# A change to a kernel

A Trainium2 kernel in Tile. Each change is traced through the code before it is run; then its result is given, and at the end why.

## The inputs

From the reference program:

~~~python
D_MODEL = 1024
BATCH = 1
SEQ = 1024
DEPTH = 2
DEC_BATCH = 1
DEC_SEQ = 1024
PAST_LEN = 128
GRID_W = 64
D_MIX = D_MODEL
D_POOL = D_MODEL // 4
POOL_GROUPS = 4
POOL_GW = D_POOL // POOL_GROUPS
POOL_WINDOWS = (2, 4, 8, 16)
HEAD_DIM = 64
N_Q_HEADS = (D_MODEL // 2) // HEAD_DIM
N_KV_HEADS = 2
GQA_GROUP = N_Q_HEADS // N_KV_HEADS
D_ATTN = N_Q_HEADS * HEAD_DIM
D_KV = N_KV_HEADS * HEAD_DIM
D_RG = D_MODEL // 4
RG_BLOCKS = 4
RG_BW = D_RG // RG_BLOCKS
CONV_W = 4
RG_C = 8.0
ROPE_THETA = 10000.0
Q_BLOCK = 128
EPS = 1e-6
D_IN = D_POOL + D_ATTN + 2 * D_KV + D_RG + D_MIX
kernel_name = "hymba_pool_gqa_rglru_encoder"
_drawn_inputs = setup_inputs
def setup_inputs(seed: int = 0) -> dict:
    key = jax.random.key(seed)
    ks = jax.random.split(key, 24)
    f32 = jnp.float32
    nrm = lambda k, shape, s: jax.random.normal(k, shape, f32) * s
    u_lam = jax.random.uniform(ks[20], (DEPTH, 2, D_RG), f32, 0.9, 0.999)
    s_lam = u_lam ** (1.0 / RG_C)
    return {
        "x_prompt": nrm(ks[0], (BATCH, SEQ, D_MODEL), 1.0),
        "x_sample": nrm(ks[1], (DEC_BATCH, DEC_SEQ, D_MODEL), 1.0),
        "c_prompt": nrm(ks[2], (BATCH, D_MODEL), 1.0),
        "c_sample": nrm(ks[3], (DEC_BATCH, D_MODEL), 1.0),
        "ada_w": nrm(ks[4], (DEPTH, D_MODEL, 3 * D_MODEL), 0.5 * D_MODEL ** -0.5),
        "ada_b": nrm(ks[5], (DEPTH, 3 * D_MODEL), 0.02),
        "norm_pre": 1.0 + nrm(ks[6], (DEPTH, D_MODEL), 0.05),
        "norm_post": 1.0 + nrm(ks[7], (DEPTH, D_MODEL), 0.05),
        "w_in": nrm(ks[8], (DEPTH, D_MODEL, D_IN), D_MODEL ** -0.5),
        "w_out": nrm(ks[9], (DEPTH, D_MIX, D_MODEL), D_MIX ** -0.5),
        "pool_w": nrm(ks[10], (DEPTH, POOL_GROUPS, POOL_GW, POOL_GW), POOL_GW ** -0.5),
        "pool_scale": 1.0 + nrm(ks[11], (DEPTH, D_POOL), 0.1),
        "q_norm": 1.0 + nrm(ks[12], (DEPTH, HEAD_DIM), 0.05),
        "k_norm": 1.0 + nrm(ks[13], (DEPTH, HEAD_DIM), 0.05),
        "conv_w": nrm(ks[14], (DEPTH, CONV_W, D_RG), CONV_W ** -0.5),
        "conv_b": nrm(ks[15], (DEPTH, D_RG), 0.02),
        "rg_wa": nrm(ks[16], (DEPTH, 2, RG_BLOCKS, RG_BW, RG_BW), RG_BW ** -0.5),
        "rg_ba": nrm(ks[17], (DEPTH, 2, D_RG), 0.02),
        "rg_wx": nrm(ks[18], (DEPTH, 2, RG_BLOCKS, RG_BW, RG_BW), RG_BW ** -0.5),
        "rg_bx": nrm(ks[19], (DEPTH, 2, D_RG), 0.02),
        "rg_lambda": jnp.log(s_lam) - jnp.log1p(-s_lam),
    }
def setup_inputs(seed=0):
    import zlib
    import numpy as np
    out = dict(_drawn_inputs(seed))
    spreads = {}
    factors = {'pool_scale': 4.587,
     'q_norm': 8.0,
     'k_norm': 8.0,
     'rg_ba': 64.0,
     'rg_bx': 33.183,
     'conv_b': 3.135}
    for name, (base, spread) in spreads.items():
        noise = np.random.default_rng([zlib.crc32(name.encode()), seed]).standard_normal(out[name].shape)
        drawn = base * np.exp(spread * noise) if base else spread * noise
        out[name] = __import__('jax').numpy.asarray(drawn.astype(out[name].dtype))
    for name, factor in factors.items():
        out[name] = (out[name] * factor).astype(out[name].dtype)
    return out
~~~

## The kernel

This version passes the check below. Parts that the changes do not touch are left out, as marked.

~~~python
from bisect import insort
from contextlib import ExitStack
import concourse.bass as bass
import concourse.tile as tile
from concourse import mybir
from concourse._compat import with_exitstack
from concourse.masks import make_identity
F32 = mybir.dt.float32
F32R = mybir.dt.float32r
F16 = mybir.dt.float16
I32 = mybir.dt.int32
AF = mybir.ActivationFunctionType
ALU = mybir.AluOpType
AX = mybir.AxisListType
P = 128
D = 1024
T = 1024
NK = D // P
HD = 64
EPS = 1e-6
DEPTH = 2
C_POOL, C_Q, C_K, C_V, C_RG, C_GATE = 0, 256, 768, 896, 1024, 1280
PSHIFT = 9.704060527839234
R_ADAB, R_NPRE, R_NPOST, R_PSC, R_CW, R_CB, R_BA, R_BX, R_LAM = 0, 24, 32, 40, 42, 50, 52, 56, 60
TUNE = [
# ... lines 26 to 44 stand in the diff
LAYER = [
    dict(fly=5, keep=2, wfly=1, wfrom=(0, 0), wrank=95.9, ada=-9.6, akeep=4),
    dict(fly=4, keep=3, wfly=1, wfrom=(1, 0), wrank=136.8, ada=81.4, akeep=7),
]
LAT = {
    "P": dict(P=0.0, A=0.197, D=0.196, G=0.2, S=0.2), "A": dict(P=0.06, A=0.14, D=0.14, G=0.06, S=0.14),
    "D": dict(P=0.2, A=0.17, D=0.13, G=0.155, S=0.15), "G": dict(P=0.13, A=0.075, D=0.06, G=0.06, S=0.1),
    "X": dict.fromkeys("PADGS", 0.1),
}
PARTS = {}
# ... lines 55 to 60 stand in the diff
class Order:
    def __init__(self, pools):
        self.now = 0.0
        self.free_at = dict.fromkeys("PADGSX", 0.0)
        self.ready, self.last, self.home = {}, {}, {}
# ... lines 66 to 71 stand in the diff
    def spawn(self, rank, gen):
        self.live.append([rank, gen, None])
    def eligible(self, n):
        if n is None:
            return 0.0
        eng, on, bufs, keep, cond = n
        if cond is not None and not cond():
            return None
# ... lines 80 to 85 stand in the diff
            if k and p not in self.avail and self.claims[p] < k:
                return None
            if k:
                t = max(t, a[k - 1])
        if "|" in eng:
            t = max(t, min(self.free_at[e] - self.tune[e] for e in eng.split("|")))
        else:
# ... lines 93 to 100 stand in the diff
        while self.live:
            best = None
            for z in self.live:
                t = self.eligible(z[2])
                if t is None:
                    continue
                key = (max(t, self.now), z[0])
                if best is None or key < best[0]:
                    best = (key, z)
            if best is None and not self.tight:
                self.tight = True
                continue
            if best is None:
                raise RuntimeError(f"no stream can go on at {self.now}: {[(z[0], z[1].__name__, z[2][2:4], z[2][4] and z[2][4]()) for z in self.live]}"
                    f" {({p: len(a) for p, a in self.avail.items()}, self.claims, sorted(self.home))}")
            self.tight = False
            (self.now, _), z = best
            try:
                z[2] = next(z[1])
            except StopIteration:
                self.live.remove(z)
# ... lines 122 to 130 stand in the diff
        if port:
            t = self.port(e, t, dur)
            self.held.append((t, t + dur, e))
            if len(self.held) > 80:
# ... lines 135 to 144 stand in the diff
            u = max((b for a, b, w in self.held if w != e and a < t + dur - 0.05 and b > t + 0.02), default=None)
            if u is None:
                return t
            t = u
    def clock(self, t):
# ... lines 150 to 154 left out
    def dma(self, dur, outs, ins, hold, tail, e="S"):
        t = max(self.now, self.free_at[e], self.lanes[self.issued % 8])
        for ap in ins:
            t = max(t, self.there(ap.name, "S"))
        for ap in outs:
            t = max(t, self.last.get(ap.name, 0.0))
        x = max(t + 1.3, self.free_at["X"])
        self.free_at["X"] = x + dur
        self.free_at[e] = max(t + hold, x + dur - (1.8 if hold > 1.0 else 9.0))
        t = x + dur + tail
        self.lanes[self.issued % 8] = t
        self.issued += 1
        for ap in (*ins, *outs):
            self.last[ap.name] = max(self.last.get(ap.name, 0.0), t)
        for ap in outs:
            self.ready.setdefault(ap.name, {})["X"] = t
    def mark(self, name, *tiles):
        self.ready[name] = {}
        for x in tiles:
            for w, t in self.ready[key(x)].items():
                self.ready[name][w] = max(self.ready[name].get(w, 0.0), t)
        return Mark(name)
    def claim(self, name, n, sticky=False):
        self.claims[name] = self.claims.get(name, 0) + n
        if sticky:
            self.sticky.add(name)
    def unclaim(self, name):
        self.claims.pop(name)
    def take(self, pool, tile):
        self.avail.get(pool, self.avail["s"]).pop(0)
        self.home[tile.name] = pool
        if pool not in self.avail:
            self.claims[pool] -= 1
            assert self.claims[pool] >= 0, pool
# ... lines 189 to 194 stand in the diff
                self.claims[pool] += 1
def need(eng="", on=(), cond=None, keep=0, **bufs):
    return eng, on, bufs, keep, cond
def cols(ap):
    n = 1
    for x in ap.shape[1:]:
        n *= x
    return n
@with_exitstack
def tile_hymba_encoder(
    ctx: ExitStack,
    tc: tile.TileContext,
    x_prompt: bass.AP,
    x_sample: bass.AP,
    c_prompt: bass.AP,
    c_sample: bass.AP,
    ada_w: bass.AP,
    ada_b: bass.AP,
    norm_pre: bass.AP,
    norm_post: bass.AP,
    w_in: bass.AP,
    w_out: bass.AP,
    pool_w: bass.AP,
    pool_scale: bass.AP,
    q_norm: bass.AP,
    k_norm: bass.AP,
    conv_w: bass.AP,
    conv_b: bass.AP,
    rg_wa: bass.AP,
    rg_ba: bass.AP,
    rg_wx: bass.AP,
    rg_bx: bass.AP,
    rg_lambda: bass.AP,
    rope_cos: bass.AP,
    rope_sin: bass.AP,
    edge_rcnt: bass.AP,
    y_prompt: bass.AP,
    y_sample: bass.AP,
    nsl: int = 2 * DEPTH,
# ... lines 234 to 250 stand in the diff
        uid[0] += 1
        return f"{s}_{uid[0]}"
    def slot(shape, dt, name, pool="s"):
        return od.take(pool, sp.tile(shape, dt, tag="s", name=nm(name)))
    def half(shape, dt, name):
        return od.take("h", hp_.tile(shape, dt, tag="h", name=nm(name)))
# ... lines 257 to 267 stand in the diff
        if rhs.dtype == F32:
            d = max(4 * n * 0.000417, 0.214) if out.shape[0] == P else 0.26
        else:
            d = {128: 0.0025 + n * 0.000418, 64: 0.0135 + n * 0.000208, 32: 0.02 + n * 0.000095}[out.shape[0]]
        od.op("P", d, [out], [lhsT, rhs])
    def tp(out, in_, idn):
        nc.tensor.transpose(out, in_, idn)
        od.op("P", 0.125 if in_.dtype == F32 else 0.06, [out], [in_])
    table = {}
    def act(out, in_, func, accum=None, scale=None, bias=None):
        kw = {k: v for k, v in (("scale", scale), ("bias", bias), ("accum_out", accum)) if v is not None}
        nc.scalar.activation(out=out, in_=in_, func=func, **kw)
        ptr = [x for x in (scale, bias) if isinstance(x, bass.AP)]
        d = (0.051 if psum(in_) else 0.093) + cols(in_) * 0.000833 + 0.093 * (len(ptr) + (accum is not None))
        if func in (AF.Sqrt, AF.Exp, AF.Tanh) and table.get("t") != (func == AF.Sqrt):
            table["t"] = func == AF.Sqrt
            d += 1.28
        od.op("A", d, [out] + ([accum] if accum is not None else []), [in_] + ptr)
    def fast(*aps):
        return not any(psum(a) for a in aps)
    def tt(out, a, b, op, e="D"):
        eng = {"D": nc.vector, "G": nc.gpsimd}[e]
        eng.tensor_tensor(out=out, in0=a, in1=b, op=op)
        n = cols(out)
# ... lines 292 to 298 stand in the diff
            d = 0.148 + 0.00255 * n
        else:
            d = 0.148 + (0.001665 if b.ap[-1][0] == 0 or len(b.ap) > 2 and any(s == 0 for s, _ in b.ap[1:]) else 0.002105) * n
        od.op(e, d, [out], [a, b], e == "G" or fast(a, b))
    def ts(out, a, s1, s2, op0, op1=None, e="D"):
        eng = {"D": nc.vector, "G": nc.gpsimd}[e]
        if op1 is None:
            eng.tensor_scalar(out=out, in0=a, scalar1=s1, scalar2=None, op0=op0)
# ... lines 307 to 313 stand in the diff
        ptr = [s] if isinstance(s, bass.AP) else []
        od.op("D", 0.07 + 0.06 * len(ptr) + 0.00104 * cols(out), [out], [a, b] + ptr, fast(a, b))
    def copy(out, a):
        nc.vector.tensor_copy(out, a)
        od.op("D", 0.07 + (0.00052 if fast(a) else 0.00104) * cols(out), [out], [a], fast(a) and cols(out) % 2 == 0)
    def red(out, a, op, **kw):
        nc.vector.tensor_reduce(out=out, in_=a, op=op, **{"axis": AX.X, **kw})
        od.op("D", 0.07 + 0.00104 * cols(a), [out], [a])
    def recip(out, a):
        nc.vector.reciprocal(out=out, in_=a)
        od.op("D", 0.07 + 0.0061 * cols(a), [out], [a])
    def scan(out, a, b, op0, op1):
        nc.vector.tensor_tensor_scan(out=out, data0=a, data1=b, initial=0.0, op0=op0, op1=op1)
        od.op("D", 0.07 + 0.00214 * cols(a), [out], [a, b], True)
    def dma(out, in_, e="S"):
        {"S": nc.sync, "A": nc.scalar}[e].dma_start(out=out, in_=in_)
        write, read = (x.space == bass.MemoryType.DRAM for x in (out, in_))
        sb = in_ if write else out
        d = max(0.02, sb.shape[0] * cols(sb) * (2 if sb.dtype == F16 else 4) / 360e3)
        hold, tail = (0.38, 5.9 if cols(sb) == 1 else 0.05) if write else (0.45, 0.95) if read else (0.63, 0.3)
        od.dma(d, [out], [in_], hold, tail, e)
    def dma_t(out, in_):
        nc.sync.dma_start_transpose(out=out, in_=in_)
        od.dma(2.3 * cols(in_) / 2048, [out], [in_], 1.7, 0.6)
    def soonest(*choice):
        def end(c):
            t = max(od.free_at[c[0]], od.now)
            if c[0] in "DG":
                t = od.port(c[0], t, c[1])
            return t + c[1] - (c[2] if len(c) > 2 else od.tune["slack"] if c[0] == "G" else 0.0)
        return min(choice, key=end)[0]
    def sub_any(out, a, b, *slack):
        n = cols(out)
        tt(out, a, b, ALU.subtract, soonest(("D", 0.00104 * n), ("G", 0.0022 * n, *slack)))
    def copy_any(out, a):
        n = cols(out)
        if soonest(("D", 0.00052 * n), ("A", 0.00083 * n + 0.1)) == "D":
            copy(out, a)
        else:
            act(out, a, AF.Copy)
    def mul_any(out, a, s):
        n = cols(out)
        if soonest(("D", 0.00052 * n), ("A", 0.00083 * n + 0.19)) == "D":
            ts(out, a, s, None, ALU.mult)
        else:
            act(out, a, AF.Copy, scale=s)
# ... lines 360 to 374 left out
    ident = cp.tile([P, P], F32, name="ident")
# ... lines 376 to 382 left out
    junk = cp.tile([P, 1024], mybir.dt.bfloat16, name="junk")
# ... lines 384 to 386 left out
    def x_src(n, t):
        return x_in[n % 2][t * P:(t + 1) * P, :] if n < 2 else x_mid[n % 2][t]
# ... lines 389 to 401 left out
        ps = bank("tot")
# ... lines 403 to 408 left out
    G = {}
# ... lines 410 to 428 left out
        ps = bank("prT")
# ... lines 430 to 440 left out
        act(w, az, AF.Exp, scale=-1.0)
# ... lines 442 to 459 left out
    def silu_c():
        yield need("S", h=1, cond=lambda: G.get("adas", 0) >= START["crow"])
        cr = half([16, P], F32, "crow")
# ... lines 463 to 465 left out
        ps = bank("cT")
# ... lines 467 to 472 left out
        act(th, ct, AF.Tanh, scale=0.5)
# ... lines 474 to 482 left out
    def ada_gen(l, groups, rank, keep):
        if ("mod", l) not in G:
            G["mod", l] = cp.tile([P, 24, 2], F32, name=f"mod{l}")
        mod = G["mod", l]
# ... lines 487 to 496 left out
        yield need(cond=lambda: "sc" in G)
        for g in groups:
# ... lines 499 to 509 left out
            row = half([P, 512], F32, "modr")
            act(row, ps, AF.Copy)
            yield need("P", [row])
            pt = ps[:, :8]
            for j in range(4):
                mm(pt[:, 2 * j:2 * j + 2], row[:, j * P:(j + 1) * P], pick, True, True)
            yield need("D", [ps], cond=lambda: l in PT)
            m = mod[:, 4 * g:4 * g + 4, :]
            tt(m, pt.rearrange("p (c s) -> p c s", s=2),
               PT[l][:, R_ADAB + 4 * g:R_ADAB + 4 * g + 4].unsqueeze(2).broadcast_to([P, 4, 2]), ALU.add)
            free(ps, row)
            if g == 3:
                gpre = cp.tile([P, 8, 2], F32, name=f"gpre{l}")
# ... lines 523 to 529 stand in the diff
                for s in range(2):
                    tt(gpo[:, :, s], mod[:, 16:24, s], PT[l][:, R_NPOST:R_NPOST + 8], ALU.mult)
                for s in range(2):
                    yield need("P", [gpo], b=1, h=1)
                    ps = bank("gpT")
                    tp(ps[:8, :P], gpo[:, :, s], ident)
                    yield need("D", [ps])
                    gr = half([8, P], F32, "gpr")
                    copy(gr, ps[:8, :P])
                    yield need("S", [gr])
                    gs = dr.tile([D], F32, name=f"gscr{l}{s}")
# ... lines 541 to 560 stand in the diff
        stt(b2, gpre.rearrange(flat), 1024.0, gpre.rearrange(flat), ALU.mult, ALU.mult)
        tt(c2, shift.rearrange(flat), shift.rearrange(flat), ALU.mult)
        tt(b2, b2, c2, ALU.add)
        red(sq, b2, ALU.add)
        sh = cp.tile([P, 1], F32, name=f"sh{l}")
        yield from scale_gen(sq, sh, 16384.0)
        G["hs", l] = sh
    def tables_gen(n):
        l = n // 2
# ... lines 570 to 576 stand in the diff
        gb = half([P, 2, HD], F32, "gb")
        tabs = {key: slot([P, 2, 8, HD], F32, "tab" + key) for key in "kq"}
        dma(cosb, rope_cos.rearrange("(t p) d -> p t d", p=P))
        dma(sinb, rope_sin.rearrange("(t p) d -> p t d", p=P))
        dma(gb[:, 0, :], q_norm[l].partition_broadcast(P))
        dma(gb[:, 1, :], k_norm[l].partition_broadcast(P))
        yield need("D", [gb])
        mx, r = small(2, "gm"), small(2, "gr")
        red(mx, gb, ALU.max, apply_absolute_value=True)
# ... lines 586 to 588 left out
        for i in range(2):
            ts(gb[:, i, :], gb[:, i, :], r[:, i:i + 1], 1024.0, ALU.mult, ALU.mult)
        sc = cp.tile([P, 1], F32, name=f"qksc{n}")
        ts(sc, mx[:, 0:1], mx[:, 1:2], 0.125 * 2.0 ** -20, ALU.mult, ALU.mult)
        G["qksc", n] = sc
        yield need("G", [cosb, sinb, gb])
        for i, key in ((1, "k"), (0, "q")):
            tab = tabs[key]
            g = gb[:, i, :]
# ... lines 598 to 601 left out
            G["tab" + key, n] = tab
        free(cosb, sinb, gb)
    def rgw_gen(n):
        l = n // 2
# ... lines 606 to 612 stand in the diff
        lo = slot([P, 2, 2, 2, P], F32R, "rglo")
        nc.gpsimd.memset(raw.rearrange("p a b c d -> p (a b c d)"), 0.0)
        od.op("G", 0.9, [raw], [])
        if n == 0:
# ... lines 617 to 619 left out
        for kind, src in enumerate((rg_wa, rg_wx)):
            for z in range(2):
                for h in range(2):
                    dma(raw[64 * h:64 * h + 64, z, kind, :, 64 * h:64 * h + 64],
                        src[l, z].rearrange("(c h) d e -> h d c e", h=2)[h])
        if n % 2 == 0:
            for h in range(2):
                dma(pw[64 * h:64 * h + 64, :, 64 * h:64 * h + 64], pool_w[l].rearrange("(c h) d e -> h d c e", h=2)[h])
        yield need("A", [raw])
        f = "p a b c d -> p (a b c d)"
        copy_any(hi.rearrange(f), raw.rearrange(f))
        yield need("D|G", [hi])
        sub_any(lo.rearrange(f), raw.rearrange(f), f32(hi.rearrange(f)))
        free(raw)
        G["rgw", n] = (hi, lo)
# ... lines 635 to 640 stand in the diff
        def load(j):
            yield need(s=8, cond=lambda: G.get("adas", 0) >= START["x"][j])
            xs = []
            for t in range(4 * j, 4 * j + 4):
                yield need("SX")
                xt = slot([P, D], F32, "xt")
                dma(xt, x_src(0, t))
                xs.append(xt)
            xT[j] = [slot([P, 2, 512], F32, "xT") for _ in range(4)]
            PARTS.update((x.name, 512) for x in xT[j])
            for k in range(NK):
                xT[j, k] = xT[j][k // 2][:, k % 2, :]
            for t in range(4):
                spawn(rank, norm(j, xs, t))
        def norm(j, xs, t):
            ss, rs = small(1, "ss"), small(1, "rs")
            yield need("A", [xs[t]])
            act(junk, xs[t], AF.Square, accum=ss)
            yield need("G", [ss])
            ts(rs, ss, 1.0 / D, EPS, ALU.mult, ALU.add, "G")
            tt(rs, rs, neghalf[:, :1], ALU.pow, "G")
            yield need("D", [rs])
            ts(xs[t], xs[t], rs, None, ALU.mult)
            done[j] = done.get(j, 0) + 1
            if done[j] == 4:
                yield from turn(j, xs)
        def turn(j, xs):
            H[0, j] = od.take("H", hT_.tile([P, 2, NK, 512], F16, tag="H", name=nm("hT")))
            PARTS[H[0, j].name] = 512
            G["hc", 0, j] = True
            for k in range(NK):
                yield need("P", xs, b=1)
                ps = bank("xT")
# ... lines 674 to 682 stand in the diff
                        act(xT[j, k], ps, AF.Identity, scale=g, bias=b)
                else:
                    copy_any(xT[j, k], ps)
                free(ps)
                spawn(rank - 0.1 + 0.01 * k, modulate(j, k))
            free(*xs)
# ... lines 689 to 699 stand in the diff
                    act(hi, x, AF.Identity, scale=g, bias=b)
                yield need("D", [x])
# ... lines 702 to 792 stand in the diff
    WD, WU = {}, {}
    def wsplit_gen(n, c0, ncol, key, rank, keep):
        l, first = n // 2, n % 2 == 0
        kper = 1024 // ncol
        nt = NK // kper
        w = []
        def unscale(s):
            yield need("D", [s], cond=lambda: ("hs", l) in G)
            c = small(1, "c")
            tt(c, s, G["hs", l], ALU.mult)
            u = cp.tile([P, 3], F32, name=nm("wu"))
# ... lines 804 to 806 left out
            WU[(l, *key)] = u
        if first:
            yield need("SX", s=2 * nt, keep=keep)
            raw = [slot([P, kper, ncol], F32, "wraw") for _ in range(nt)]
            w += [slot([P, 2, kper, ncol], F16, "w") for _ in range(nt)]
# ... lines 812 to 824 left out
            for i in range(nt):
                yield from split_any(w[i][:, 0].rearrange(flat), w[i][:, 1].rearrange(flat), raw[i].rearrange(flat), s)
                free(raw[i])
                if n + 1 < nsl:
                    yield need("S", [w[i]])
                    WD[n + 1, key, i] = dr.tile([P, 2, kper, ncol], F16, name=nm("wd"))
# ... lines 831 to 836 left out
        yield need(cond=lambda: (l, *key) in WU)
        def get(k):
            t = w[k // kper]
            return t[:, 0, k % kper, :], t[:, 1, k % kper, :]
        get.tiles = w
        get.u = WU[(l, *key)]
        W[(n, *key)] = get
    VF = {}
    QS, KS, QT, KT = {}, {}, {}, {}
    def rope_gen(n, ps, nh, tab, t0, epsc, done):
# ... lines 847 to 857 left out
        ss, rs = small(8, "qss")[:, :2 * nh], small(8, "qrs")[:, :2 * nh]
        th = "p t (h d) -> p (t h) d"
        red(ss, sq.rearrange(th, d=HD), ALU.add)
# ... lines 861 to 872 left out
        tt(t1.rearrange(th, d=HD), t1.rearrange(th, d=HD), rs.unsqueeze(2).broadcast_to([P, 2 * nh, HD]), ALU.mult,
           soonest(("D", 0.00104 * n_), ("G", 0.0022 * n_)))
        free(sq)
        yield need("", [t1])
        if nh == 4:
            g, j, t4, qs = done("q")
# ... lines 879 to 883 left out
        else:
            for kv in range(2):
                ks = KS[n, kv]
# ... lines 887 to 893 left out
    def qk_transpose(src, out, key):
# ... lines 895 to 904 left out
        pairs = t.rearrange("p (b u) c -> p b u c", u=2)
# ... lines 906 to 908 left out
    def qkv_gen(n, g, rank):
        tk = ("tabk" if g == 0 else "tabq", n)
        yield need(cond=lambda: (n, "qkv", g) in W)
# ... lines 912 to 920 left out
        def rope(ps, tp_):
            j = tp_ // 2
            def done(what):
# ... lines 924 to 928 left out
                if cnt[0] == 4:
                    if g == 0:
                        for kv in range(2):
                            spawn(rank, qk_transpose(KS.pop((n, kv)), KT, (n, kv)))
# ... lines 933 to 935 left out
            if g == 0:
                yield need("A", [ps])
                act(VF[n][:, 2 * tp_:2 * tp_ + 2, :], ps.rearrange("p (t c) -> p t c", t=2)[:, :, P:256], AF.Copy)
            yield need(cond=lambda: tk in G)
            yield from rope_gen(n, ps, 4 if g else 2, G[tk], 2 * tp_, epsc, done)
        for tp_ in range(4):
            j = tp_ // 2
            t4 = (2 * tp_) % 4
            if g and tp_ % 2 == 0:
                yield need(s=1)
                QS[n, g, j] = slot([P, 2, 4, 4, HD], F16, "qs")
            yield need("P", b=1, **h_there(n, (2 * tp_, 2 * tp_ + 1), 0))
            ps = bank("qkv")
            for t in range(2):
                o = ps[:, t * 256:(t + 1) * 256]
                c0 = (t4 + t) * P
                for k in range(NK):
                    if k % 4 == 0 or n == 0 and t == 0:
                        yield need("P", **h_there(n, (2 * tp_, 2 * tp_ + 1), k))
                    hi, lo = hT(n, j, k)
                    whi, wlo = w(k)
                    mm(o, hi[:, c0:c0 + P], whi, k == 0, False)
                    mm(o, hi[:, c0:c0 + P], wlo, False, False)
                    mm(o, lo[:, c0:c0 + P], whi, False, k == NK - 1)
            spawn(rank, rope(ps, tp_))
# ... lines 961 to 963 left out
    def vprep_gen(n):
# ... lines 965 to 967 left out
        mx, m1, e, r = [small(1, "vm") for _ in range(4)]
        red(mx, flat, ALU.max, apply_absolute_value=True)
        yield need("P", [mx], b=1)
        ps = bank("vm")
        tp(ps[:1, :P], mx, ident)
# ... lines 973 to 1003 left out
    def attn_gen(n, rank):
        SUM, TMP, O, DONE = {}, {}, {}, {}
        fly = [0]
        def unit(i, S):
# ... lines 1008 to 1018 left out
            hh = slot([P, 2, 1024], F16, "hh", "u")
# ... lines 1020 to 1088 left out
        yield need(s=nfly + 2, cond=lambda: G.get(("rgc", n)) == 1 and G["side", n] >= TUNE[n]["s0"])
        od.claim("u", nfly + 2, True)
        for i in range(NU):
# ... lines 1092 to 1100 left out
            S = bank2("S")
# ... lines 1102 to 1104 left out
            for f in range(2):
                rows = slice(64 * f, 64 * f + 64)
# ... lines 1107 to 1113 left out
        yield need(cond=lambda: fly[0] == 0)
        od.unclaim("u")
    MIX = {}
    YS = {}
    def chunk_mm(n, w, j, out):
        yield need("P", b=1, **h_there(n, range(4 * j, 4 * j + 4)))
        ps = bank("ch")
        for k in range(NK):
            if k % 2 == 0:
                yield need("P")
            hi, lo = hT(n, j, k)
# ... lines 1125 to 1129 left out
    def gate_gen(n, c, w, rank):
        yield need(s=1)
        sg = slot([P, T], F32, "sg")
        cnt, done = [0], [0]
# ... lines 1134 to 1136 left out
        def tail(j, ps):
# ... lines 1138 to 1144 left out
            v, ss = sg[:, j * 512:(j + 1) * 512], YS[n][:, j, c:c + 1]
# ... lines 1146 to 1165 left out
        yield need(s=4)
# ... lines 1167 to 1227 left out
    def rg_gen(n, cc, w, rank):
        pt = PT[n // 2]
        yield need(s=8, cond=lambda: ("rgw", n) in G)
        G["rgc", n] = cc
        u, xc = slot([P, T], F32, "ru"), slot([P, T], F32, "rxc")
        more = [slot([P, T], F32R, "rxh"), slot([P, T], F32R, "rxl")] + [slot([P, T], F32, "rt") for _ in range(4)]
# ... lines 1234 to 1246 left out
    def rg_tail(n, cc, cw, u, xc, xhi, xlo, *rt):
# ... lines 1248 to 1256 left out
        yield need(cond=lambda: ("rgw", n) in G)
        ghi, glo = G["rgw", n]
        A, TH, E = {}, {}, {}
        for z in range(2):
            zc = 2 * z + cc
            t = {}
            for kind in range(2):
                t[kind] = rt[2 * z + kind]
                for j in range(2):
                    yield need("P", [xhi, xlo, ghi, glo], b=1)
                    ps = bank("rg")
                    xs = slice(j * 512, (j + 1) * 512)
# ... lines 1269 to 1312 left out
        yield need(cond=lambda: (n, "qkv", 0) in W or ("qkvd", n, 0) in G or ("side", n) in G)
# ... lines 1314 to 1320 left out
        yield need(cond=lambda: ("hc", n, 1) in G)
# ... lines 1322 to 1369 left out
        yield need(cond=lambda: G.get(("side", n), 0) >= TUNE[n]["wos"])
# ... lines 1371 to 1394 left out
        yield need(cond=lambda: n in SY)
# ... lines 1396 to 1406 left out
    def wout_gen(n, rank):
        l, s = divmod(n, 2)
        left = {}
        cl = f"d{n}"
# ... lines 1411 to 1417 left out
        def tile_gen(t, S, tiles):
            ts_ = slice(t * P, (t + 1) * P)
# ... lines 1420 to 1432 left out
            ss, rs = small(2, "oss"), small(1, "ors")
# ... lines 1434 to 1437 left out
            o, xt = slot([P, D], F32, "ot", cl), slot([P, D], F32, "xres", cl)
# ... lines 1439 to 1464 left out
        for t in range(8):
            if t in (0, 3, 6):
                yield need(b=2, cond=lambda: t == 0 or G.get(("ot", n)) == 8)
                tiles = [bank("W") for _ in range(2)]
                S = tiles
# ... lines 1470 to 1486 left out
        yield need(cond=lambda: ("qkvd", 0, 1) in G)
        yield from ada_gen(0, (4, 5), START["ada"], START["keep"])
    def ada1_gen():
        yield need(cond=lambda: ("wt", 0) in G)
# ... lines 1491 to 1496 left out
        yield need(cond=lambda: ("sided", n - 1) in G)
        yield from hprep_gen(n, 100 * n + TUNE[n]["h"])
    def qw_gen(n):
# ... lines 1500 to 1503 left out
        keep = TUNE[n]["qkeep"]
# ... lines 1505 to 1507 left out
        yield need(cond=lambda: ("qkvd", n, 0) in G)
# ... lines 1509 to 1511 left out
        yield need(cond=lambda: G.get(("rgc", n)) == 1)
# ... lines 1513 to 1553 left out
def kernel(**inputs):
# ... lines 1555 to 1563 left out
    for name, a in every.items():
        arrays[f"in_{name}_dram"] = a
        args.append(nc.dram_tensor(f"in_{name}_dram", a.shape, _mybir.dt.from_np(a.dtype), kind="ExternalInput").ap())
    for i, (shape, dtype) in enumerate(_OUTS):
        dt = _mybir.dt.from_np(_np.dtype(dtype))
        args.append(nc.dram_tensor(f"out_{i}_dram", shape, dt, kind="ExternalOutput").ap())
# ... lines 1570 to 1573 left out
~~~

## The check

Each version is built for the chip and then run in the instruction-level simulator with its race detector on. The run must end, and the outputs must be finite and agree with the reference within bounds. A version can fail by a data race, a semaphore race, a deadlock, NaN or inf, wrong values, a read of memory that it has not written, or a refusal by the build. The simulator fills memory that was never written with NaN and refuses most reads of bytes that still belong to an earlier tile. Tile gives a tile its slot at its first write; tiles of one tag take their slots in the order in which the code first writes them, while other ready work may be reordered; a deadlock over slots is found when the kernel is built.

## Change 1, to the kernel above

~~~diff
--- before.py
+++ after.py
@@ -26,19 +26,19 @@
     dict(h=-40.6, tab=-88.8, rgw=-14.1, qw=-19.1, q=50.1, main=50.7, v=29.0, rgt=35.7, attn=31.7,
          wprep=39.6, wo=64.7, side=66.9, gate=2.07, ysc=82.0, ysp=74.4, w=-3.2, work=6, ds=3, nfly=7,
          s0=7, pace=(4, 56), wos=8, deep=3, f_major=2, spare=3, qkeep=4, wkeep=4, wokeep=0, slack=1.56,
-         hslack=2.12, margin=0.35, P=0.6, A=0.3, D=0.6, G=1.25, S=1.15, X=2.5),
+         hslack=2.12, nb=4, np=3, margin=0.35, P=0.6, A=0.3, D=0.6, G=1.25, S=1.15, X=2.5),
     dict(h=-68.5, tab=-62.9, rgw=-35.0, qw=-64.1, q=-61.9, main=64.2, v=-177.1, rgt=20.6, attn=-40.2,
          wprep=130.4, wo=39.5, side=65.0, gate=1.4, ysc=41.6, ysp=112.1, w=79.4, work=10, ds=2, nfly=5,
          s0=1, pace=(16, 64), wos=11, deep=3, f_major=7, spare=3, qkeep=5, wkeep=0, wokeep=2, slack=2.9,
-         hslack=3.89, margin=0.05, P=0.44, A=0.525, D=0.525, G=1.0, S=1.61, X=2.75),
+         hslack=3.89, nb=4, np=3, margin=0.05, P=0.44, A=0.525, D=0.525, G=1.0, S=1.61, X=2.75),
     dict(h=-55.4, tab=-67.4, rgw=-39.2, qw=-41.5, q=-16.9, main=29.5, v=29.0, rgt=42.2, attn=-26.1,
          wprep=68, wo=111.4, side=71.5, gate=0.71, ysc=125.6, ysp=98.1, w=96.9, work=10, ds=2, nfly=7,
          s0=4, pace=(14, 42), wos=9, deep=2, f_major=5, spare=4, qkeep=3, wkeep=2, wokeep=2, slack=1.78,
-         hslack=1.74, margin=0.3, P=0.675, A=1.43, D=0.675, G=0.625, S=0.37, X=0.99),
+         hslack=1.74, nb=4, np=3, margin=0.3, P=0.675, A=1.43, D=0.675, G=0.625, S=0.37, X=0.99),
     dict(h=-46.8, tab=-21, rgw=-81.5, qw=-57.6, q=24.2, main=-13.0, v=65.0, rgt=57.1, attn=41.1,
          wprep=140.8, wo=-93.4, side=67.8, gate=1.48, ysc=5.4, ysp=72.8, w=67.8, work=8, ds=3, nfly=4,
          s0=3, pace=(0, 61), wos=12, deep=4, f_major=5, spare=3, qkeep=2, wkeep=0, wokeep=4, slack=2.56,
-         hslack=2.65, margin=0, P=0.71, A=0.69, D=0.69, G=1.53, S=2.1, X=0.18),
+         hslack=2.65, nb=4, np=3, margin=0, P=0.71, A=0.69, D=0.69, G=1.53, S=2.1, X=0.18),
 ]
 START = dict(x=(9, 16), xr=(-52.351018858838174, -15.14021837348157), h=-52.4, qw=-124.6, qw2=-72.5, qwa=9,
              prt=9, crow=6, prow=2, ada=82.2, keep=0)
@@ -55,6 +55,11 @@
 def key(ap):
     step = PARTS.get(ap.name)
     return f"{ap.name}/{ap.offset // step}" if step else ap.name
+def keys(ap):
+    if not ap.name.startswith("psum"):
+        return (key(ap),)
+    c = ap.offset % 4096
+    return [f"psum/{i}" for i in range(c // 512, (c + sum(s * (n - 1) for s, n in list(ap.ap)[1:])) // 512 + 1)]
 class Mark:
     def __init__(self, name):
         self.name = name
@@ -66,6 +71,7 @@
         self.avail = {p: [0.0] * n for p, n in pools.items()}
         self.held, self.lanes, self.issued = [], [0.0] * 8, 0
         self.claims, self.sticky = {}, set()
+        self.banks, self.taken, self.single, self.pairs = [0.0] * 8, [False] * 8, 0, 0
         self.window, self.busy, self.warm = 0, 0.0, False
         self.live, self.tight = [], False
         self.tune = TUNE[0]
@@ -80,6 +86,12 @@
         t = 0.0
         for p, k in bufs.items():
             k = k() if callable(k) else k
+            if p in "bS":
+                u = self.room(p, k)
+                if u is None:
+                    return None
+                t = max(t, u)
+                continue
             a = self.avail.get(p, self.avail["s"])
             if k and len(a) < k + ((0 if self.tight else keep() if callable(keep) else keep) + sum(self.claims.values()) if p == "s" else 0):
                 return None
@@ -93,8 +105,27 @@
             for e in eng:
                 t = max(t, self.free_at[e] - self.tune[e])
         for ap in on() if callable(on) else on:
-            t = max(t, self.there(key(ap), eng[0] if eng else "D") + (self.tune["margin"] if "P" in eng else 0.0))
+            for n in keys(ap):
+                t = max(t, self.there(n, eng[0] if eng else "D") + (self.tune["margin"] if "P" in eng else 0.0))
         return t
+    def room(self, p, k):
+        if p == "b":
+            a = sorted(t for t, x in zip(self.banks, self.taken) if not x)
+            return None if len(a) < k or self.single + k > self.tune["nb"] else a[k - 1]
+        if self.pairs >= self.tune["np"]:
+            return None
+        return min((max(self.banks[i:i + 2]) for i in range(7) if not any(self.taken[i:i + 2])), default=None)
+    def bank(self, k):
+        def cost(i):
+            around = sum(not self.taken[j] for j in (i - 1, i + k) if 0 <= j < 8)
+            return max(self.now, *self.banks[i:i + k], 0.0), around, i if k > 1 else -i
+        i = min((i for i in range(9 - k) if not any(self.taken[i:i + k])), key=cost)
+        self.taken[i:i + k] = [True] * k
+        if k == 1:
+            self.single += 1
+        else:
+            self.pairs += 1
+        return i
     def there(self, name, e):
         return max((t + LAT[w][e] for w, t in self.ready.get(name, {}).items()), default=0.0)
     def run(self):
@@ -122,9 +153,11 @@
     def op(self, e, dur, outs, ins, port=False):
         t = max(self.now, self.free_at[e])
         for ap in ins:
-            t = max(t, self.there(key(ap), e))
+            for n in keys(ap):
+                t = max(t, self.there(n, e))
         for ap in outs:
-            t = max(t, self.last.get(key(ap), 0.0))
+            for n in keys(ap):
+                t = max(t, self.last.get(n, 0.0))
         if e == "P":
             dur *= self.clock(t)
             self.busy += dur
@@ -135,10 +168,10 @@
                 del self.held[:40]
         self.free_at[e] = t + dur
         for ap in (*ins, *outs):
-            for n in (ap.name, key(ap)):
+            for n in (ap.name, *keys(ap)):
                 self.last[n] = max(self.last.get(n, 0.0), t + dur)
         for ap in outs:
-            for n in (ap.name, key(ap)):
+            for n in (ap.name, *keys(ap)):
                 self.ready.setdefault(n, {})[e] = t + dur
     def port(self, e, t, dur):
         while True:
@@ -189,6 +222,15 @@
         return tile
     def free(self, *tiles):
         for tile in tiles:
+            if tile.name.startswith("psum"):
+                ks = [int(n[5:]) for n in keys(tile)]
+                for i in ks:
+                    self.banks[i], self.taken[i] = self.last.get(f"psum/{i}", 0.0), False
+                if len(ks) == 1:
+                    self.single -= 1
+                else:
+                    self.pairs -= 1
+                continue
             pool = self.home.pop(tile.name)
             insort(self.avail.get(pool, self.avail["s"]), self.last.get(tile.name, 0.0))
             if pool in self.sticky and pool in self.claims:
@@ -234,17 +276,17 @@
 ):
     nc = tc.nc
     ctx.enter_context(tc.manual_schedule())
-    NS, NH, NB, NPS = 37, 8, 4, 2
+    NS, NH = 37, 8
     cp = ctx.enter_context(tc.tile_pool(name="cp", bufs=1))
     sp = ctx.enter_context(tc.tile_pool(name="sp", bufs=NS))
     hp_ = ctx.enter_context(tc.tile_pool(name="hp", bufs=NH))
     hT_ = ctx.enter_context(tc.tile_pool(name="hT", bufs=2))
     sm = ctx.enter_context(tc.tile_pool(name="sm", bufs=24))
     sums = ctx.enter_context(tc.tile_pool(name="sums", bufs=4))
-    psS = ctx.enter_context(tc.tile_pool(name="psS", bufs=NPS, space=bass.MemoryType.PSUM))
-    psB = ctx.enter_context(tc.tile_pool(name="psB", bufs=NB, space=bass.MemoryType.PSUM))
+    ps_ = ctx.enter_context(tc.tile_pool(name="ps", bufs=1, space=bass.MemoryType.PSUM))
+    banks = ps_.tile([P, 4096], F32, name="psum")
     dr = ctx.enter_context(tc.tile_pool(name="dr", bufs=1, space=bass.MemoryType.DRAM))
-    od = Order({"s": NS, "H": 2, "h": NH, "b": NB, "S": NPS})
+    od = Order({"s": NS, "H": 2, "h": NH})
     free, spawn = od.free, od.spawn
     uid = [0]
     def nm(s):
@@ -257,11 +299,13 @@
     def small(n, name, dt=F32):
         return sm.tile([P, n], dt, tag="m", name=nm(name))
     def bank(name):
-        return od.take("b", psB.tile([P, 512], F32, tag="b", name=nm(name)))
+        i = od.bank(1)
+        return banks[:, 512 * i:512 * i + 512]
     def bank2(name):
-        return od.take("S", psS.tile([P, 1024], F32, tag="S", name=nm(name)))
+        i = od.bank(2)
+        return banks[:, 512 * i:512 * i + 1024]
     def psum(ap):
-        return ap.name in od.home and od.home[ap.name] in "bS"
+        return ap.space == bass.MemoryType.PSUM
     def mm(out, lhsT, rhs, start, stop):
         nc.tensor.matmul(out, lhsT, rhs, start=start, stop=stop)
         n = cols(rhs)
@@ -292,7 +336,9 @@
         if e == "D":
             d = 0.07 + 0.00104 * n
         elif op == ALU.pow:
-            d = 0.3 + 0.1645 * n
+            d = 0.356 + 0.16 * n
+        elif n <= 8:
+            d = 0.23
         elif out.dtype == F16:
             d = 0.148 + 0.00188 * n
         elif out.ap[-1][0] == 2:
@@ -307,7 +353,7 @@
         else:
             eng.tensor_scalar(out=out, in0=a, scalar1=s1, scalar2=s2, op0=op0, op1=op1)
         ptr = [x for x in (s1, s2) if isinstance(x, bass.AP)]
-        d = 0.07 + 0.06 * len(ptr) + (0.00052 if fast(a) else 0.00104) * cols(out) if e == "D" else 0.162 + 0.083 * len(ptr)
+        d = 0.07 + 0.06 * len(ptr) + (0.00052 if fast(a) else 0.00104) * cols(out) if e == "D" else 0.21 + 0.083 * len(ptr)
         od.op(e, d, [out], [a] + ptr, e == "G" or fast(a) and cols(out) % 2 == 0)
     def stt(out, a, s, b, op0, op1):
         nc.vector.scalar_tensor_tensor(out=out, in0=a, scalar=s, in1=b, op0=op0, op1=op1)
@@ -523,7 +569,8 @@
                 for s in range(2):
                     stt(gpre[:, :, s], mod[:, 8:16, s], 1.0, PT[l][:, R_NPRE:R_NPRE + 8], ALU.add, ALU.mult)
                 G["mod", l, "h"] = gpre, mod[:, 0:8, :]
-                spawn(rank + (5 if l == 0 else 0), h_rows_gen(l, gpre, mod[:, 0:8, :]))
+                if l:
+                    spawn(rank, columns(l))
                 yield from h_scale_gen(l, gpre, mod[:, 0:8, :])
             if g == 5:
                 gpo = cp.tile([P, 8, 2], F32, name=f"gpo{l}")
@@ -541,20 +588,6 @@
                     dma(gs.rearrange("(c p) -> c p", p=P), gr)
                     free(ps, gr)
                     G["gscr", l, s] = gs
-    def h_rows_gen(l, gpre, shift):
-        yield need("P", [gpre, shift], b=1)
-        ps = bank("hrT")
-        for i in range(4):
-            tp(ps[:8, i * P:(i + 1) * P], (gpre, shift)[i % 2][:, :, i // 2], ident)
-        yield need("D", [ps], h=1)
-        rows = half([8, 4, P], F32, "hrow")
-        copy(rows, ps[:8, :].rearrange("k (r c) -> k r c", c=P))
-        free(ps)
-        yield need("S", [rows])
-        d = dr.tile([4, D], F32, name=f"hrow{l}")
-        dma(d.rearrange("r (k c) -> k r c", c=P), rows)
-        free(rows)
-        G["hrow", l] = d
     def h_scale_gen(l, gpre, shift):
         b2, c2, sq = small(16, "hb"), small(16, "hc"), small(1, "hq")
         flat = "p k s -> p (k s)"
@@ -570,7 +603,7 @@
         if n:
             yield need(cond=lambda: ("sided", n - 1) in G)
         else:
-            yield need(cond=lambda: "hgb" in G)
+            yield need(cond=lambda: ("hgb", 0) in G)
         yield need("SX", s=4, h=1, keep=0 if n else 2)
         cosb = slot([P, 8, HD], F32, "cosb")
         sinb = slot([P, 8, HD], F32, "sinb")
@@ -606,7 +639,7 @@
         if n:
             yield need(cond=lambda: ("sided", n - 1) in G and G.get("pooled", 0) == 2 * n)
         else:
-            yield need(cond=lambda: "hgb" in G)
+            yield need(cond=lambda: ("hgb", 0) in G)
         yield need("SX", s=3)
         raw = slot([P, 2, 2, 2, P], F32, "rgraw")
         hi = slot([P, 2, 2, 2, P], F32R, "rghi")
@@ -635,6 +668,13 @@
     H = {}
     def spare(n):
         return lambda: TUNE[n]["spare"] if n and ("yd", n - 1) not in G else 0
+    def columns(l):
+        yield need("D", lambda: [G["hs", l]], cond=lambda: ("hs", l) in G)
+        gpre, shift = G["mod", l, "h"]
+        gb = cp.tile([P, 2, 8, 2], F32, name=f"hgb{l}")
+        ts(gb[:, 0], gpre, G["hs", l], None, ALU.mult)
+        ts(gb[:, 1], shift, G["hs", l], None, ALU.mult)
+        G["hgb", l] = gb
     def h0_gen(rank):
         xT = {}
         done = {}
@@ -674,9 +714,9 @@
                 for t in range(4):
                     tp(ps[:, t * P:(t + 1) * P], xs[t][:, k * P:(k + 1) * P], ident)
                 yield need("A|D", [ps])
-                if "hgb" in G:
+                if ("hgb", 0) in G:
                     done["h", j, k] = True
-                    g, b = (G["hgb"][:, i, k, 0:1] for i in range(2))
+                    g, b = (G["hgb", 0][:, i, k, 0:1] for i in range(2))
                     if soonest(("D", 0.66), ("A", 0.66)) == "D":
                         ts(xT[j, k], ps, g, b, ALU.mult, ALU.add)
                     else:
@@ -689,11 +729,11 @@
         def modulate(j, k):
             x = xT[j, k]
             hi, lo = hT(0, j, k)
-            yield need("A|D", lambda: [x, G["hgb"]], cond=lambda: "hgb" in G)
+            yield need("A|D", lambda: [x, G["hgb", 0]], cond=lambda: ("hgb", 0) in G)
             if ("h", j, k) in done:
                 copy_any(hi, x)
             else:
-                g, b = (G["hgb"][:, i, k, 0:1] for i in range(2))
+                g, b = (G["hgb", 0][:, i, k, 0:1] for i in range(2))
                 if soonest(("D", 0.46), ("A", 0.7)) == "D":
                     ts(hi, x, g, b, ALU.mult, ALU.add)
                 else:
@@ -702,91 +742,73 @@
                 ts(x, x, g, b, ALU.mult, ALU.add)
             yield need("D|G", [x, hi])
             sub_any(lo, x, hi, TUNE[0]["hslack"])
-            G["hk", j, k] = od.mark(f"hk{j}_{k}", hi, lo)
+            G["hk", 0, j, k] = od.mark(f"hk0_{j}_{k}", hi, lo)
             done["m", j] = done.get(("m", j), 0) + 1
             if done["m", j] == 8:
                 free(*xT[j])
-                for t in range(4 * j, 4 * j + 4):
-                    G["ht", 0, t] = od.mark(f"ht0_{t}", H[0, j])
-        def columns():
-            yield need("D", lambda: [G["hs", 0]], cond=lambda: ("hs", 0) in G)
-            gpre, shift = G["mod", 0, "h"]
-            gb = cp.tile([P, 2, 8, 2], F32, name="hgb")
-            ts(gb[:, 0], gpre, G["hs", 0], None, ALU.mult)
-            ts(gb[:, 1], shift, G["hs", 0], None, ALU.mult)
-            G["hgb"] = gb
-        spawn(-99.9, columns())
+        spawn(-99.9, columns(0))
         spawn(START["xr"][0], load(0))
         spawn(START["xr"][1], load(1))
-        yield need(cond=lambda: "hgb" in G)
+        yield need(cond=lambda: ("hgb", 0) in G)
     def hprep_gen(n, rank):
         l, s = divmod(n, 2)
-        cl, cr = f"h{n}", f"r{n}"
-        work = TUNE[n]["work"]
-        row = {}
-        left = [8]
-        def rows():
-            yield need("SX", cond=lambda: ("hrow", l) in G, **{cr: 2})
-            g, b = slot([P, D], F32, "grow", cr), slot([P, D], F32, "brow", cr)
-            dma(g, G["hrow", l][2 * s].partition_broadcast(P))
-            dma(b, G["hrow", l][2 * s + 1].partition_broadcast(P))
-            yield need("D", [b], cond=lambda: ("hs", l) in G)
-            ts(b, b, G["hs", l], None, ALU.mult)
-            row["g"], row["b"] = g, b
-        def token(t, xt, hh):
-            kc = "p (k c) -> p k c"
+        cl = f"h{n}"
+        done = {}
+        def norm(j, xs, t):
             ss, rs = small(1, "ss"), small(1, "rs")
-            yield need("A", [xt])
-            act(junk, xt, AF.Square, accum=ss)
+            yield need("A", [xs[t]])
+            act(junk, xs[t], AF.Square, accum=ss)
             yield need("G", [ss])
             ts(rs, ss, 1.0 / D, EPS, ALU.mult, ALU.add, "G")
             tt(rs, rs, neghalf[:, :1], ALU.pow, "G")
-            yield need("D", lambda: [rs, row["g"]], cond=lambda: "g" in row)
-            ts(rs, rs, G["hs", l], None, ALU.mult)
-            stt(xt, xt, rs, row["g"], ALU.mult, ALU.mult)
-            yield need("D|G", [xt, row["b"]])
-            tt(xt, xt, row["b"], ALU.add, soonest(("D", 1.13), ("G", 2.3, TUNE[n]["hslack"])))
-            yield need("A|D", [xt])
-            copy_any(hh[:, 0], xt.rearrange(kc, c=P))
-            yield need("D|G", [hh])
-            sub_any(hh[:, 1], xt.rearrange(kc, c=P), hh[:, 0], TUNE[n]["hslack"])
-            free(xt)
-            yield need("S", [hh])
-            j, t4 = divmod(t, 4)
-            dma_t(H[n, j].rearrange("p q k c -> p (q k) c")[:, :, t4 * P:(t4 + 1) * P], hh.rearrange("p q k c -> p (q k c)"))
-            free(hh)
-            G["ht", n, t] = od.mark(f"ht{n}_{t}", H[n, j])
-            left[0] -= 1
-            if left[0] == 0:
-                free(row["g"], row["b"])
-                od.unclaim(cl)
-                od.unclaim(cr)
-        def more():
-            for _ in range(work // 2 - 1):
-                yield need(s=2, keep=spare(n))
-                if left[0] < 2:
-                    return
-                od.claim(cl, 2, True)
-        yield need(s=4, keep=spare(n))
-        od.claim(cl, 2, True)
-        od.claim(cr, 2)
-        spawn(rank - 0.2, more())
-        spawn(rank - 0.1, rows())
-        for t in range(8):
-            if t % 4 == 0:
-                yield need(H=1)
-                H[n, t // 4] = od.take("H", hT_.tile([P, 2, NK, 512], F16, tag="H", name=nm("hT")))
-                G["hc", n, t // 4] = True
-                od.tune = TUNE[n]
-            yield need("SX", cond=lambda: n == 1 or ("xd", n - 2, t) in G, **{cl: 2})
-            xt, hh = slot([P, D], F32, "xt", cl), slot([P, 2, NK, P], F16, "hh", cl)
-            dma(xt, x_src(n, t))
-            spawn(rank + 0.01 * t, token(t, xt, hh))
+            yield need("A|D", [rs])
+            mul_any(xs[t], xs[t], rs)
+            done[j] = done.get(j, 0) + 1
+            if done[j] == 4:
+                for k in range(NK):
+                    spawn(rank - 0.1 + 0.01 * k, turn(j, k, xs))
+        def turn(j, k, xs):
+            yield need("P", xs, b=1)
+            ps = bank("xT")
+            for t in range(4):
+                tp(ps[:, t * P:(t + 1) * P], xs[t][:, k * P:(k + 1) * P], ident)
+            done["t", j] = done.get(("t", j), 0) + 1
+            if done["t", j] == 8:
+                free(*xs)
+            yield need("A|D", lambda: [ps, G["hgb", l]], cond=lambda: ("hgb", l) in G)
+            g, b = (G["hgb", l][:, i, k, s:s + 1] for i in range(2))
+            if soonest(("D", 0.72), ("A", 0.66)) == "D":
+                ts(ps, ps, g, b, ALU.mult, ALU.add)
+            else:
+                act(ps, ps, AF.Identity, scale=g, bias=b)
+            hi, lo = hT(n, j, k)
+            yield need("A|D", [ps])
+            if soonest(("D", 0.6), ("A", 0.48)) == "D":
+                copy(hi, ps)
+            else:
+                act(hi, ps, AF.Copy)
+            yield need("D", [ps, hi])
+            tt(lo, ps, hi, ALU.subtract)
+            free(ps)
+            G["hk", n, j, k] = od.mark(f"hk{n}_{j}_{k}", hi, lo)
+        for j in range(2):
+            yield need(H=1, s=4, keep=spare(n))
+            H[n, j] = od.take("H", hT_.tile([P, 2, NK, 512], F16, tag="H", name=nm("hT")))
+            PARTS[H[n, j].name] = 512
+            G["hc", n, j] = True
+            od.tune = TUNE[n]
+            od.claim(cl, 4)
+            xs = []
+            for t in range(4 * j, 4 * j + 4):
+                yield need("SX", cond=lambda: n == 1 or ("xd", n - 2, t) in G, **{cl: 1})
+                xt = slot([P, D], F32, "xt", cl)
+                dma(xt, x_src(n, t))
+                xs.append(xt)
+                spawn(rank + 0.01 * t, norm(j, xs, t % 4))
+            od.unclaim(cl)
     def h_there(n, ts_, k=None):
-        if n == 0:
-            ks = range(k or 0, 8 if k is None else k + 1)
-            return dict(on=lambda: [G["hk", ts_[0] // 4, k] for k in ks], cond=lambda: all(("hk", ts_[0] // 4, k) in G for k in ks))
-        return dict(on=lambda: [G["ht", n, t] for t in ts_], cond=lambda: all(("ht", n, t) in G for t in ts_))
+        ks = range(k or 0, 8 if k is None else k + 1)
+        return dict(on=lambda: [G["hk", n, ts_[0] // 4, k] for k in ks], cond=lambda: all(("hk", n, ts_[0] // 4, k) in G for k in ks))
     def hT(n, j, k):
         return H[n, j][:, 0, k, :], H[n, j][:, 1, k, :]
     W = {}
~~~

### Trace

1. Hunks in order.
- TUNE: adds `nb=4, np=3`.
- `keys(ap)`: a PSUM access maps to names `psum/i`, one per 512 columns.
- `Order.__init__`, `eligible`, `room`, `bank`, `op`, `free`: the Python scheduler hands out the 8 banks itself.
- Pools `psS` and `psB` become one tile `banks` `[P, 4096]` F32. `bank` and `bank2` return slices of it, and `psum()` tests the memory space.
- Cost constants in `tt` and `ts`: model only.
- `ada_gen`: spawns `columns(l)` for l=1; `h_rows_gen` and the DRAM tile `hrow` go.
- `"hgb"` becomes `("hgb", l)`; `"hk"` gains n; the `"ht"` marks go.
- `hprep_gen`: `H[n, j]` (tag "H", 2 slots) is written per k chunk through PE transposes instead of per token tile by `dma_t`.
- `h_there`: the per-k form now serves every n.

2. PSUM space. 4096 × 4 B = 16384 B per partition, which is 8 banks of 2 KiB. The old total was 4 × 2048 + 2 × 4096 = 16384 B. It fits exactly, and every slice starts at `512 * i`, a bank edge.

3. Can two users get one bank? `bank(k)` picks only i with `not any(self.taken[i:i + k])`. `nb + 2*np` = 10 exceeds 8, but `room` also counts untaken banks. `free` on a slice at i=3 gives c=1536, last column 2047, keys `psum/3`. On a pair at i=4 it gives c=2048, last 3071, banks 4 and 5. The books balance. `p in "bS"` matches neither "s", "h", "H", "u" nor `h1`.

4. Is bank reuse ordered without tile releases? The Trainium skill, PSUM — Partial Sum Buffer, states that two engines on one bank and quadrant collide. Tile serializes same-bank accesses by two engines within one tensor, and all accesses are now in one tensor. In `turn` the chain is PE write, A or D in place, A or D read, D read, then `free(ps)`; the next PE writer follows those readers. The row-tile matmuls of `attn_gen` are left out.

5. New operands in `turn`. `ts(ps, ps, g, b, ...)` and `act(ps, ps, AF.Identity, ...)` write F32, a 4-byte type, into PSUM from VectorE or ScalarE. `tt(lo, ps, hi, ALU.subtract)` uses the default `e="D"`, has one PSUM tensor input and an F16 output in SBUF. GpSimd touches only `ss`, `rs` and `neghalf`. Four transposes fill columns 0 to 511 of `ps` before it is read. All legal.

6. Values. Old: x·rs·hs·g + hs·b. New: `mul_any(xs[t], xs[t], rs)`, transpose, then times `gb[:, 0]` = gpre·hs plus `gb[:, 1]` = shift·hs, at column `s:s + 1` and chunk k. After the transpose partition p is feature k·128+p, the layout `h0_gen` uses with s=0. `columns(0)` is spawned by `h0_gen`, `columns(1)` at g == 3, after `G["mod", l, "h"]` is set. The arithmetic agrees.

7. SBUF slots. `need(H=1, s=4)`, `od.claim(cl, 4)`, four `slot(..., cl)` bring the claim 4, 3, 2, 1, 0, then `unclaim`. `free(*xs)` comes after the eighth turn has issued its transposes, so no reader of `xs` is emitted later.

8. Scheduler stall? Up to four `turn` streams hold all `nb` single banks while waiting for `("hgb", l)`. For n=1, `("hgb", 0)` exists. For n=2 it needs `ada_gen(1, ...)`, which takes banks itself. `ada1_gen` starts at `("wt", 0)`, `hprep_gen(2)` at `("sided", 1)`; the lines that relate the two are left out. Any other use of `"ht"` would also be in omitted lines.

9. Readers of H. `chunk_mm` calls `h_there(n, range(...))` with k=None, so `ks = range(0, 8)` and it waits for all eight marks. That reader is closed.

10. `qkv_gen` is unchanged. It first yields `h_there(n, (2 * tp_, 2 * tp_ + 1), 0)`, and inside the loop `if k % 4 == 0 or n == 0 and t == 0: yield need("P", **h_there(..., k))`. For n=0, t=0 every k is checked. For n>0 only k=0 and k=4 yield. Before the change those two yields waited on `("ht", n, t)`, which covered all 8 chunks of both token tiles. Now k=0 gives `range(0, 1)` and k=4 gives `range(4, 5)`. The matmuls on `hT(n, j, 1..3)` are emitted once `hk` 0 exists, those on `hT(n, j, 5..7)` once `hk` 4 exists. No printed line waits for chunks 1, 2, 3, 5, 6, 7.

11. Does the schedule cover the gap? `run` picks by `(max(t, self.now), rank)`, time first. Turn ranks use h = -68.5, -55.4, -46.8, below `q` and `main` of the same slice; the rank passed to `qkv_gen` is left out. If it is one of those, turns win free banks first. Take n=1, j=0 with four banks free: turns 0 to 3 take them, turns 4 to 7 take the banks as these are freed, and `qkv` gets the next one, freed by turn 4. Chunks 0 to 3 are then emitted, and so is `hk` 4. Turns 5, 6, 7 may still be open.

12. Model times from there. `qkv` starts 0.2 + 0.05 after its mark at the earliest, or when the bank frees. Twelve matmuls of 256 columns cost 12 × 0.11 = 1.3 warm. The k=4 yield is eligible at PE free minus 0.44, about 0.9 later, and then emits k=4 to 7 in one go. Each turn costs about 0.7 for the modulate, 0.5 to 0.6 for the copy and 0.6 for the subtract on D alone, with latencies of 0.13 to 0.17 between them. Three open turns carry about 5.5 of work on two engines. Turn 7 got its bank one release before `qkv`, about 0.6 to 0.9 earlier, and its chain is 0.5 of transposes, then 0.2 + 0.7 + 0.15 + 0.5 before the subtract's `need("D", [ps, hi])` can pass: about 2.05. `qkv` reaches k=4 about 1.5 to 1.8 after turn 7 starts, or a little later if the transposes delay PE. The margin favours the reader being emitted first, and work of slice n-1 on A and D widens it.

13. Consequence. Under `tc.manual_schedule()` the matmul `mm(o, lo[:, c0:c0 + P], whi, ...)` on chunk 7 is traced before `tt(lo, ps, hi, ...)`. Tile then sees a read followed by a write and orders the write after it, so this is no race. `H[1, 0]` already holds a slot from its first write, and with `bufs=2` that slot belonged to an `H[0, ·]` tile. The unwritten chunk still holds that tile's bytes, and the simulator refuses such a read. The exposure repeats for n = 1, 2, 3 and j = 0, 1.

14. Weighing. Space, bank bookkeeping, operands and arithmetic close. The stall of step 8 would come first, at build, but rests on omitted lines. The dropped wait in `qkv_gen` is in the printed code. It is harmless only if every first `qkv` pass over a fresh `H[n, j]` arrives late, for instance held by `(n, "qkv", g) in W`, in all six cases. The forecast is a refused read of `H[n, j]` chunks not yet written, probably at n=1.

Verdict before the run: it reads memory that it has not written, or goes out of bounds (chance of passing: 30 in 100).

### Result

The version read memory that it had not written, or went out of bounds.

~~~text
RuntimeError: Attempt to read data for sbuf tensor hT_1755_15233 (id: 1723) accessed memory that's potentially conflicting with
  - hT_1168_9821 (line 796, id: 1152)
~~~

## Trying a fix

Steps 10 and 13 found it: `hT_1755_15233` is the half-written tile read, and `hT_1168_9821` is its slot's earlier owner. Line 796, that owner's, is the `od.take("H", ...)` of `hprep_gen`, so the reader is at n of 2 or more. The wait must cover all eight chunks.

~~~diff
--- before.py
+++ after.py
@@ -967,5 +967,5 @@
                 yield need(s=1)
                 QS[n, g, j] = slot([P, 2, 4, 4, HD], F16, "qs")
-            yield need("P", b=1, **h_there(n, (2 * tp_, 2 * tp_ + 1), 0))
+            yield need("P", b=1, **h_there(n, (2 * tp_, 2 * tp_ + 1), None if n else 0))
             ps = bank("qkv")
             for t in range(2):
~~~

For n above 0 `qkv_gen` now takes its bank only once all eight `hk` marks exist, so every write of the chunks is emitted before its matmuls; n = 0 keeps its check per chunk. No bank is held while a `turn` still needs one. The new waits move the schedule, so a stall over banks or slots, or a fault in a left-out line hidden by this stop, remains possible but less likely. Chance of passing: 78 in 100.

The patched version passed the check.

The run confirms the order of emission in `qkv_gen`; it was not run on a chip. The patch cures the fault but over-orders: for n above 0 it gives up starting on chunk 0 while later chunks are open, and leaves the inner waits redundant; `if k % 4 == 0 or t == 0` is the finer place. "No bank is held while a `turn` still needs one" is too wide: this pass holds none only while it waits for its marks; a `rope` may.

## Why change 1 failed

A matmul traced before the write it should follow gets no dependence on that write: Tile sees a read and then a write. The check's rule decides the case: the simulator refuses most reads of bytes that still belong to an earlier tile, and this matmul's read is one of them.

Before the change, `("ht", n, t)` was set only after `dma_t` had filled all eight chunks of a token tile, so the thinned yields were enough. A chip would likely multiply the earlier slice's activations and give wrong values (not run).

The trace in hindsight. Step 10 decided it: for n>0 only k=0 and k=4 yield inside the loop. Step 13's mechanism of the stale `H` slot stands; the place forecast in step 14, "probably at n=1", does not.

Steps 11 and 12 rested on a left-out rank and estimated model times; the message does not confirm chunk 7, and it speaks against n=1. Counted from the diff, line 796 of the failing version is `H[n, j] = od.take(...)` in `hprep_gen`, so the earlier tile belongs to slice 1 or later, not to an `H[0, ·]` tile as in step 13's example, and the tile read most likely belongs to slice 2 or 3. Step 4 left the `attn_gen` row tiles unseen, and step 8 rested on left-out lines. The build ended, so the step 8 stall did not occur. The patched version differs by one line, so the banks and operands of steps 2 to 5 pass the simulator; the chip is not run.

To carry over. When a producer's ready marks change from one per token tile to one per k chunk, go through every consumer loop and check that some wait before each read covers the chunk that it reads, above all where a condition such as `k % 4 == 0` thins the waits.
